# A change to a kernel

A Trainium2 kernel in raw Bass. Each change is traced through the code before it is run; then its result is given, and at the end why.

## The inputs

From the reference program:

~~~python
D_MODEL = 1024
BATCH = 1
SEQ = 256
DEPTH = 2
HG_HEADS = 4
HG_KDIM = 128
HG_VDIM = 128
HG_CHUNK = 64
ATT_GROUPS = ((128, 1), (512, 4), (2048, 16))
N_GROUPS = 3
ATT_HEADS = 4
ATT_DIM = 128
ROPE_THETA = 500000.0
ROPE_DIM = ATT_DIM // 4
D_FF = 4 * D_MODEL
EPS = 1e-6
HG_QK_W = HG_HEADS * HG_KDIM
HG_V_W = HG_HEADS * HG_VDIM
ATT_W = ATT_HEADS * ATT_DIM
ATT_QKV_W = 3 * N_GROUPS * ATT_W
SPLITS = (HG_QK_W, HG_QK_W, HG_V_W, HG_V_W, ATT_QKV_W, D_MODEL, D_MODEL)
N_IN = HG_QK_W + HG_QK_W + HG_V_W + HG_V_W + ATT_QKV_W + D_MODEL + D_MODEL
PLE_DIM = 256
HEAD_DIM = 64
DIFF_HEADS = 4
DIFF_QK = 2 * HEAD_DIM
DIFF_V = 2 * HEAD_DIM
FOX_HEADS = 4
FOX_DIM = HEAD_DIM
RET_HEADS = 4
RET_DIM = HEAD_DIM
WA = DIFF_HEADS * DIFF_V
WB = FOX_HEADS * FOX_DIM
WC = RET_HEADS * RET_DIM
MIX_WIDTH = WA + WB + WC
IN_SIZES = (DIFF_HEADS * DIFF_QK, DIFF_HEADS * DIFF_QK, WA, WB, WB, WB, FOX_HEADS, WC, WC, WC, WC)
IN_COLS = sum(IN_SIZES)
Q_BLOCK = 128
RET_CHUNK = 128
def setup_inputs(seed=0):
    out = dict(first_inputs(seed))
    for name, value in second_inputs(seed + 1).items():
        if name != "x":
            out[name + "_2"] = value
    return out
def setup_inputs(seed=0):
    import zlib
    import numpy as np
    out = dict(_drawn_inputs(seed))
    spreads = {}
    factors = {'ple_norm_2': 3.126, 'norm1_g': 3.14, 'hg_norm_g': 2.84, 'lambda_q2_2': 4.423}
    for name, (base, spread) in spreads.items():
        noise = np.random.default_rng([zlib.crc32(name.encode()), seed]).standard_normal(out[name].shape)
        drawn = base * np.exp(spread * noise) if base else spread * noise
        out[name] = __import__('jax').numpy.asarray(drawn.astype(out[name].dtype))
    for name, factor in factors.items():
        out[name] = (out[name] * factor).astype(out[name].dtype)
    return out
~~~

## The kernel

This version passes the check below. Parts that the changes do not touch are left out, as marked.

~~~python
import itertools
import numpy as np
import concourse.bass as bass
from concourse import mybir
from contextlib import ExitStack
F32 = mybir.dt.float32
F32R = mybir.dt.float32r
BF16 = mybir.dt.bfloat16
I8 = mybir.dt.int8
U32 = mybir.dt.uint32
ALU = mybir.AluOpType
ACT = mybir.ActivationFunctionType
AX = mybir.AxisListType
P = 128
T = 2
# ... lines 16 to 23 left out
class Sig:
# ... lines 25 to 27 left out
    def at(self, *key):
        return self.sem, self.place[key]
    def inc(self, *key):
        assert self.keys[self.n] == key, (self.sem.name, self.keys[self.n], key)
        self.n += 1
        return self.sem, 1
    def part(self, name):
        return Part(self, name)
# ... lines 36 to 38 left out
    def at(self, *key):
        return self.whole.at(self.name, *key)
    def inc(self, *key):
        return self.whole.inc(self.name, *key)
class Own:
    def __init__(self, sem):
        self.sem, self.n = sem, 0
    def inc(self):
        self.n += 1
        return self.sem, 1
    def now(self):
        return self.sem, self.n
# ... lines 51 to 54 left out
        self.side, self.flags, self.fine, self.second = [], set(), False, None
# ... lines 56 to 189 left out
def program(nc, dr, cf, cb, ci, out):
    ctx = ExitStack()
    with ctx:
# ... lines 193 to 196 left out
        def sig(name, *keys):
            if len(keys) == 1 and isinstance(keys[0], list):
                return Sig(sem("s_" + name), keys[0])
            return Sig(sem("s_" + name), itertools.product(*[range(k) if isinstance(k, int) else k for k in keys]))
# ... lines 201 to 220 left out
        sm = sb("sm", [P, 256])
# ... lines 222 to 225 left out
        BASE = sb("BASE", [P, 8])
# ... lines 227 to 308 left out
        LB, OMB, lt = sm[:, 0:4], sm[:, 4:8], sm[:, 8:32]
        ss, rs, r4 = sm[:, 32:34], sm[:, 34:36], sm[:, 40:44]
        NLAM, lp, LF = sm[:, 80:82], sm[:, 84:88], sm[:, 88:136]
        r8 = sm[:, 200:208].rearrange("p (t h) -> p t h", t=2)
        q2, r2, r1 = sm[:, 208:210], sm[:, 210:212], sm[:, 212:214]
        s4 = sm[:, 216:220].rearrange("p (t n) -> p t n", t=2)
        rows, gains_in = {}, []
        for l in range(2):
            for key, ap, n in ((("n1", l), dr["norm1_g"], 8), (("n2", l), dr["norm2_g"], 8), (("nm", l), dr["norm_mix_2"], 8),
                               (("nf", l), dr["norm_ffn_2"], 8), (("pn", l), dr["ple_norm_2"], 8),
# ... lines 319 to 352 left out
        TURNS += [(k, l) for l in range(2) for k in (("nm", "mx", "pt", "nf", "pn") if l else ("nm", "mx", "nf", "pt", "pn"))]
# ... lines 354 to 356 left out
        NORMS = [("n1", 0), ("n2", 0), ("n1", 1), ("n2", 1), ("nf", 0), ("pn", 0), ("nm", 1), ("nf", 1), ("pn", 1), ("last", 0),
# ... lines 358 to 361 left out
        roots = ([("n1", 0)] + states[0] + [("n2", 0), ("n1", 1)] + states[1] + [("n2", 1), ("two", 0), ("two", 1)] + tails[0]
                 + [("nf", 0), ("pn", 0), ("nm", 1)] + tails[1] + [("nf", 1), ("pn", 1), ("last", 0), ("last", 1)])
        rsd = sig("rsd", roots)
# ... lines 365 to 367 left out
                                                      ("o2", 1), ("pg", 1)) for j in range(2) for t in range(T)])
        gt, gcol, cst = sig("gt", 2), sig("gcol", 2), sig("cst", 1)
        bounds_v = sig("bounds_v", [("lba", 0), ("lbs", 0)])
        lba, lbe, lbs = bounds_v.part("lba"), sig("lbe", 1), bounds_v.part("lbs")
        HEADS = [0, 1, 4, 5, 6, 7, 8, 9]
        ev1 = sig("ev1", 2, 17, 2)
        hx = sig("hx", 2, HEADS, 2)
        rope, qkh, qkv = sig("rope", 2, HEADS[2:]), sig("qkh", 2, HEADS[2:]), sig("qkv", 2, HEADS[2:])
        hsg, hqv, hka, hkv = sig("hsg", 2, 2), sig("hqv", 2, 2), sig("hka", 2, 2), sig("hkv", 2)
        hs = sig("hs", [(l, li, b) for l in range(2) for li in range(9) for b in range(2 if li == 0 else 1)])
        hr, hax, hpv = sig("hr", 2, 8), sig("hax", 2), sig("hpv", 2, 2)
        hq_ = sig("hsq", [(b, l, t) for b in (1, 2) for l in range(2) for t in range(T)])
        hsq, dsq = hq_.part(1), hq_.part(2)
        hgd = sig("hgd", 2, 2)
        tasks = [(1, l, i) for l in range(2) for i in range(8)] + [(2, l, i) for l in range(2) for i in range(12)]
        att = [sig(x, tasks) for x in ("scored", "masked", "maxed", "exped", "turned", "copied", "valued")]
        (sc1, smk1, mx1, ex1, tr1a, pa1, pv1), (sc2, smk2, mx2, ex2, tr2, pa2, pv2) = ([x.part(b) for x in att] for b in (1, 2))
        tr1b, pd1 = (sig(x, [(l, i) for l in range(2) for i in range(4, 8)]) for x in ("tr1b", "pd1"))
        oad = sig("oad", 2, 2)
        zsa, zsb, bra, yy = sig("zsa", 2), sig("zsb", 2), sig("bra", 2, 2, 2), sig("yy", 2, 2, 2)
        MLP = [("m1", 0, n) for n in range(8)] + [("m1", 1, n) for n in range(8)] + [("m2", 0, n) for n in range(6)]
        mr, mu = sig("mr", [k + (t,) for k in MLP for t in range(T)]), sig("mu", [k + (t,) for k in MLP for t in range(T)])
        MLPR = [k + (r,) for k in MLP for r in range(1 if k == ("m2", 0, 5) else 2)]
        mt, mth, mtl = sig("mt", MLPR), sig("mth", MLPR), sig("mtl", MLPR)
        tg, n2q = sig("tg", 2), sig("n2q", 1)
        par_a, par_v = sig("par_a", [("lame", 0), ("rth", 0)]), sig("par_v", [("lama", 0), ("lamd", 0), ("rtl", 0)])
        (lame, rth), (lama, lamd, rtl) = (par_a.part(x) for x in ("lame", "rth")), (par_v.part(x) for x in ("lama", "lamd", "rtl"))
        e2 = sig("e2", 2, ("qkb", "vf", "qa", "ka", "va", "qkc", "vgc"), 2)
        H2X = ("qb", "kb", "qa", "ka", "qkc")
        hx2, q2h, q2v, rot2 = sig("hx2", 2, H2X, 2), sig("q2h", 2, H2X), sig("q2v", 2, H2X[:-1]), sig("rot2", 2, 2)
        rcp2, dp2 = sig("rcp2", 2, 12), sig("dp2", 2, range(4, 12))
        lfe, fz, fe, fl, lf, fxc, cum = sig("lfe", 2, 2), sig("fz", 2), sig("fe", 2), sig("fl", 2), sig("lf", 2), sig("fxc", 2), sig("cum", 2)
        dm, dn = sig("dm", 2, 12), sig("dn", 2, 2)
        rs2, rm2, rp2, rmu, rsq, ret = (sig("rs2", 2, 4), sig("rm2", 2, 4), sig("rp2", 2, 2), sig("rmu", 2), sig("rsq", 2),
                                        sig("ret", 2))
        pgs, pgm, fin = sig("pgs", 2, 2, 2), sig("pgm", 2, 2, 2), sig("fin", 2)
        fin_a, gf = sig("fin_a", 1), sig("gf", T)
# ... lines 405 to 411 stand in the diff
        zeroed, fold = sig("zeroed", 3), sig("fold", 2)
# ... lines 413 to 419 stand in the diff
        ya, yd, scm, sx = sig("ya", NE), sig("yd", NE), sig("scm", (NE - 1,), 2, 2), sig("sx", (NE - 1,), 2, 2)
        left = sig("left", 1)
        FN = FE // 512
        over_v, over_p = [], []
        for e in range(NE):
            over_v += [("sel", e), ("xg", e, 0), ("xg", e, 1), ("ptm", e)]
            over_p += [("gx", e, 0), ("gx", e, 1), ("pt", e)]
            for u in range(e * FN, e * FN + FN):
                over_v += [("h", u), ("hc", u)]
                over_p += [("w", 6 * u + k) for k in range(4)] + [("ht", u), ("w", 6 * u + 4), ("w", 6 * u + 5)]
            over_v += [("y", e)] + [("x", e, t, j) for t in range(T) for j in range(2)]
            over_p += [("sc", e, t, j) for t in range(T) for j in range(2)]
        over_v, over_p, f_sil = sig("over_v", over_v), sig("over_p", over_p), sig("over_a", NG1)
        f_sel, f_xg, f_ptm, f_h, f_hc, f_y, f_x = (over_v.part(x) for x in ("sel", "xg", "ptm", "h", "hc", "y", "x"))
        f_gx, f_pt, f_w, f_ht, f_sc = (over_p.part(x) for x in ("gx", "pt", "w", "ht", "sc"))
        def sync():
            sp = nc.sync
            xv = dr["x"][0].rearrange("(t p) d -> p t d", p=P)
            sp.dma_start(CF[:, 0:128], cf[:, 0:128]).then_inc(ld_i, 16)
            sp.dma_start(X[:, :, 0:512], xv[:, :, 0:512]).then_inc(ld_x, 16)
            sp.dma_start(X[:, :, 512:1024], xv[:, :, 512:1024]).then_inc(ld_y, 16)
            loads = iter(range(NP + 1))
            j = next(loads)
            for cut in range(NP + 1):
                if cut == first[("moe", "g", 1, 0)]:
                    sp.wait_ge(*cnt.at(0))
                    yield
                if cut == moe_end + 1:
                    yield
                    i = 0
                    for e in range(NE):
                        for n in range(FE // 512):
                            cs = slice(n * 512, n * 512 + 512)
                            src = [dr[w][0, e, kp * 512:kp * 512 + 512, cs].rearrange("(k p) n -> p k n", p=P)
                                   for w in ("moe_w_gate_2", "moe_w_up_2") for kp in range(2)]
                            src += [dr["moe_w_down_2"][0, e, n * 512 + kp * 256:n * 512 + kp * 256 + 256, :].rearrange(
                                "(k p) n -> p k n", p=P) for kp in range(2)]
# ... lines 457 to 501 left out
        def gpsimd():
            pool = nc.gpsimd
            own = Own(sem("p_step"))
            pool.memset(HALF[:, :], -0.5)
            pool.memset(BASE[:, :], float(np.exp(1.0))).then_inc(*own.inc())
            def half_of(o):
                return HALF[:, 0:8].rearrange("p (t h) -> p t h", t=2) if len(o.shape) == 3 else HALF[:, 0:o.shape[1]]
            def root(o, s, key, ready):
                pool.wait_ge(*ready)
                pool.tensor_scalar(o, s, EPS, None, ALU.add).then_inc(*own.inc())
                pool.wait_ge(*own.now())
                pool.tensor_tensor(o, o, half_of(o), ALU.pow).then_inc(*rsd.inc(*key))
            def state_roots(l):
                for t in range(T):
                    root(r4, r4, ("state", l, t), mean.at("state", l, t))
            root(rs, ss, ("n1", 0), ssq.at("n1", 0))
            state_roots(0)
            root(rs, ss, ("n2", 0), ssq.at("n2", 0))
            pool.wait_ge(*xadd.at("o1", 0, 1, 1))
            pool.memset(ZERO, 0.0).then_inc(*zeroed.inc(0))
            pool.wait_ge(*zeroed.at(0))
            for e in range(NE):
                pool.dma_start(rows_dr[e * P:e * P + P, :], ZERO).then_inc(d_zero, 16)
            root(rs, ss, ("n1", 1), ssq.at("n1", 1))
            state_roots(1)
            root(rs, ss, ("n2", 1), ssq.at("n2", 1))
            root(r1, ss, ("two", 0), n2q.at(0))
            root(r2, q2, ("two", 1), mean.at("two", 1))
            for l in range(2):
                pool.wait_ge(*fz.at(l))
                pool.tensor_tensor(LF[:, 16:24], BASE[:, :], LF[:, 16:24], ALU.pow).then_inc(*fe.inc(l))
                for t in range(T):
                    z4, p1, p2 = (x.rearrange("p (h d) -> p h d", h=8) for x in (ZT2[:, t, :], R1, R2))
                    A = rotA[:, t, :].unsqueeze(1).to_broadcast([P, 8, 64])
                    B = rotB[:, t, :].unsqueeze(1).to_broadcast([P, 8, 64])
                    pool.wait_ge(*e2.at(l, "qkc", t))
                    if t:
                        pool.wait_ge(*rot2.at(l, 0))
                    pool.tensor_tensor(p1, z4, A, ALU.mult)
                    pool.tensor_tensor(p2[:, :, 0:32], z4[:, :, 32:64], B[:, :, 0:32], ALU.mult)
                    pool.tensor_tensor(p2[:, :, 32:64], z4[:, :, 0:32], B[:, :, 32:64], ALU.mult).then_inc(*own.inc())
                    pool.wait_ge(*own.now())
                    pool.tensor_tensor(z4, p1, p2, ALU.add).then_inc(*rot2.inc(l, t))
                for t in range(T):
                    root(r4, r4, ("diff", l, t), mean.at("diff", l, t))
# ... lines 547 to 552 stand in the diff
            for t in range(T):
                for c in range(2):
                    pool.indirect_dma_start(rows_dr, bass.IndirectOffsetOnAxis(ap=IDX[c][:, t:t + 1], axis=0), XN[:, t, :], None,
                                            bounds_check=NE * P - 1, oob_is_err=False).then_inc(d_rows, 16)
            pool.wait_ge(d_rows, 64)
            for e in range(1, NE):
                if e > 1:
                    pool.wait_ge(*ya.at(e - 2))
                    pool.wait_ge(*yd.at(e - 2))
                    pool.dma_start(sums_dr[(e - 2) * P:(e - 1) * P, :], YE).then_inc(d_out, 16)
                    pool.wait_ge(d_out, 16 * (e - 1))
                pool.dma_start(YE, rows_dr[e * P:e * P + P, :]).then_inc(d_in, 16)
                pool.wait_ge(d_in, 16 * e)
            pool.wait_ge(*ya.at(NE - 2))
            pool.wait_ge(*yd.at(NE - 2))
            pool.dma_start(sums_dr[(NE - 2) * P:(NE - 1) * P, :], YE).then_inc(d_out, 16)
            for t in range(T):
                if t:
                    pool.wait_ge(*fold.at(t - 1))
                pool.memset(ar(2560, 2048), 0.0).then_inc(*zeroed.inc(1 + t))
                pool.wait_ge(*zeroed.at(1 + t))
                if t == 0:
                    pool.wait_ge(d_out, 16 * (NE - 1))
                for c in range(2):
                    pool.indirect_dma_start(YB[:, c, :], None, sums_dr, bass.IndirectOffsetOnAxis(ap=IDX[c][:, t:t + 1], axis=0),
                                            bounds_check=(NE - 1) * P - 1, oob_is_err=False).then_inc(d_back[t], 16)
            yield
            yield
            yield
            root(rs, ss, ("pn", 1), ssq.at("pn", 1))
            for t in range(T):
                o = rs[:, t:t + 1]
                pool.wait_ge(*ssq.at("last", t))
                pool.tensor_scalar(o, s4[:, t, 1:2], s4[:, t, 0:1], EPS, ALU.add, ALU.add).then_inc(*own.inc())
                pool.wait_ge(*own.now())
                pool.tensor_tensor(o, o, HALF[:, 0:1], ALU.pow).then_inc(*rsd.inc("last", t))
        def tensor():
# ... lines 590 to 1024 left out
            def experts():
# ... lines 1026 to 1030 left out
                half(("nf", 1), X, 1, (xadd.at("o2", 1, 1, 1), None))
# ... lines 1032 to 1057 left out
                def prep(e):
                    yield
                    for hf, bk in enumerate((7, 3)):
                        if (e, hf) == (0, 0):
                            pe.wait_ge(*gsel.at(e))
                            pe.wait_ge(*xnm.at(0))
# ... lines 1064 to 1251 left out
            for l in range(2):
# ... lines 1253 to 1316 left out
                for n in range(2):
# ... lines 1318 to 1321 left out
                    for t in range(T):
# ... lines 1323 to 1330 left out
                        if (n, t) == (1, 0):
                            half(("nf", l), X, 0, (xadd.at("o2", l, 0, 1), None))
                        free[bk + t] = xadd.at("o2", l, n, t)
                if l == 0:
                    lane.side.append(ple_turn())
                    mlp("m2", 0, FF2, ("nf", 0), None)
                else:
                    yield from experts()
# ... lines 1339 to 1373 left out
        def scalar():
# ... lines 1375 to 1386 left out
            def half(key, h, gains, hi=XTH, nch=4, b0=6):
                for r in range(nch // 2):
# ... lines 1389 to 1392 left out
                    else:
                        act.activation(hi[:, d0, :], pv[:, 0, :], ACT.Copy, scale=gains[2 * r])
                        act.activation(hi[:, d0 + 1, :], pv[:, 1, :], ACT.Copy, scale=gains[2 * r + 1]).then_inc(*xh.inc(*key, h, r))
            def gain4(key, h):
                return [gc(key, 4 * h + c) for c in range(4)]
            def norm(key, x0, x1):
                for t, x in enumerate((x0, x1)):
                    if x is not None:
                        act.wait_ge(*x)
                    m = act.activation(XN[:, t, :], X[:, t, :], ACT.Square, scale=D ** -0.5, accum_out=ss[:, t:t + 1])
                m.then_inc(*ssq.inc(*key))
            def gains():
                yield
                act.wait_ge(*lba.at(0))
                act.activation(lt[:, 12:20], lt[:, 4:12], ACT.Exp).then_inc(*lbe.inc(0))
            def head_task(l, g):
                for t in range(T):
                    act.wait_ge(*acc(("in1", l, g), t))
                    if (g, t) == (0, 0):
                        act.wait_ge(*rsd.at("n1", l))
                    act.mul(ZT[:, t, :], PS[:, 4 + t, :], rs[:, t:t + 1]).then_inc(*ev1.inc(l, g, t))
                yield
                for b in range(2):
# ... lines 1416 to 1419 left out
                    elif g == 1:
                        act.wait_ge(*hx.at(l, g, b))
                        act.activation(TOT[:, sl], PS[:, 6 + b, :], ACT.Sigmoid)
                        act.activation(HK[:, sl], PS[:, 6 + b, :], ACT.Sigmoid, scale=-1.0).then_inc(*hka.inc(l, b))
# ... lines 1424 to 1434 left out
            def hgrn(l):
# ... lines 1436 to 1439 left out
                for t in range(T):
# ... lines 1441 to 1443 left out
                    act.activation(SG[:, 0:512], PS[:, 2 + t, :], ACT.Square, scale=P ** -0.5).then_inc(*hsq.inc(l, t))
                    yield
                lane.flags.add(("hgrn", l))
            def plain(l, g, o, fn):
                for t in range(T):
                    act.wait_ge(*acc(("in1", l, g), t))
                    act.activation(o[t], PS[:, 4 + t, :], fn, scale=rs[:, t:t + 1]).then_inc(*ev1.inc(l, g, t))
            def attend1(l):
                def score(i):
                    b, t, h, nk = i % 2, i // 4, i % 4, 3 * P * (i // 4 + 1)
                    act.wait_ge(*mx1.at(l, i))
                    act.activation(SC[:, b, 0:nk], SC[:, b, 0:nk], ACT.Exp, scale=-1.0, bias=sm[:, 48 + 4 * b:49 + 4 * b],
                                   accum_out=sm[:, 64 + 4 * t + h:65 + 4 * t + h]).then_inc(*ex1.inc(l, i))
# ... lines 1457 to 1465 left out
            def mlp(s, l, F, nkey, start):
                key, ng = (s, l), -(-F // 512)
                for n in range(ng + 1):
                    w = min(512, F - n * 512)
                    if n < ng:
# ... lines 1471 to 1477 left out
                        for t in range(T):
                            act.wait_ge(*acc((key, kind, n), t))
                            if (n, t) == (0, 0):
                                act.wait_ge(*rsd.at(*nkey))
                            act.activation(HM[:, t, 0:w], PS[:, 4 + t, 0:w], fn, scale=rs[:, t:t + 1]).then_inc(*mr.inc(s, l, n, t))
# ... lines 1483 to 1497 left out
            def second_params():
# ... lines 1499 to 1501 left out
                act.activation(lp, lp, ACT.Exp).then_inc(*lame.inc(0))
# ... lines 1503 to 1567 left out
            def two_norms():
                half(("nm", 0), 1, gain4(("nm", 0), 1))
                for t in range(T):
                    act.wait_ge(*xadd.at("m1", 1, 1, 1))
                    act.activation(NJ[2 * t], X[:, t, :], ACT.Square, scale=D ** -0.5, accum_out=ss[:, t:t + 1])
                    m = act.activation(NJ[2 * t + 1], XN[:, t, :], ACT.Square, scale=D ** -0.5, accum_out=q2[:, t:t + 1])
                m.then_inc(*n2q.inc(0))
            def qk_task(l, name, to, rot=False):
                for t in range(T):
                    act.wait_ge(*acc(("in2", l, name), t))
                    act.mul(ZT2[:, t, :], PS[:, (2 if name == "qa" else 4) + t, :], rs[:, t:t + 1]).then_inc(*e2.inc(l, name, t))
# ... lines 1579 to 1589 left out
            def fox_gate(l):
                for t in range(T):
                    act.wait_ge(*acc(("in2", l, "vf"), t))
                    act.mul(VB[:, t, :], PS[:, 4 + t, 0:256], rs[:, t:t + 1]).then_inc(*e2.inc(l, "vf", t))
# ... lines 1594 to 1598 left out
            def qkb_task(l):
                for t in range(T):
                    act.wait_ge(*acc(("in2", l, "qkb"), t))
                    if t == 0:
                        act.wait_ge(*(rsd.at("nm", 1) if l else rs0.at(0)))
                    act.mul(QB[:, t, :, 0:64], PS[:, 2 + t, 0:256].rearrange("p (h d) -> p h d", h=4), rs[:, t:t + 1])
                    act.mul(KB[:, t, :, 0:64], PS[:, 2 + t, 256:512].rearrange("p (h d) -> p h d", h=4),
                            rs[:, t:t + 1]).then_inc(*e2.inc(l, "qkb", t))
# ... lines 1607 to 1614 left out
            def diff_norm(l, t):
# ... lines 1616 to 1618 left out
                act.activation(SQ, MIX[:, t, 0:512], ACT.Square, scale=P ** -0.5).then_inc(*dsq.inc(l, t))
# ... lines 1620 to 1622 left out
            def attend2(l):
                def ready(i):
                    return (("qkb", l) if i < 4 else ("ka", l)) in lane.flags
                def score(i):
                    b, w = i % 4, P * ((i // 2 if i < 4 else i // 4 - 1) + 1)
                    act.wait_ge(*mx2.at(l, i))
                    for j in range(2):
                        m = act.activation(SC3[:, b, j * w:j * w + w], SC3[:, b, j * w:j * w + w], ACT.Exp, scale=-1.0,
                                           bias=sm[:, 48 + 4 * b + j:49 + 4 * b + j], accum_out=sm2[:, 2 * b + j:2 * b + j + 1])
# ... lines 1632 to 1645 left out
                    if i == 7:
                        lane.side.append(diff_norm(l, 0))
                    if i == 11:
                        lane.side.insert(0, begin(diff_norm(l, 1)))
                return lane.soft(12, 2, False, ready, score, turn, value)
            def retention(l):
                for _ in range(3):
                    yield
                q3 = SQ.rearrange("p (t h d) -> p t h d", t=2, h=4)
                act.wait_ge(*rmu.at(l))
                act.activation(q3, MIX[:, :, 768:1024].rearrange("p t (h d) -> p t h d", h=4), ACT.Square,
                               scale=0.125).then_inc(*rsq.inc(l))
                yield
            def ple_turn():
                for _ in range(6):
                    yield
                half(("pt", 0), 0, [None] * 2, PTH, 2)
            def ple_product(j):
                act.wait_ge(*acc(("pp", 1), j))
                for t in range(T):
                    act.copy(PJ[t][j], PS[:, (4, 0)[j] + t, :]).then_inc(*pjd.inc(j, t))
            def begin(task):
                next(task)
                return task
            def put_va(l, t):
                act.wait_ge(*acc(("in2", l, "va"), t))
                act.mul(VA[:, t, :], PS[:, 4 + t, :], rs[:, t:t + 1]).then_inc(*e2.inc(l, "va", t))
            def put_vgc(l, t):
                act.wait_ge(*acc(("in2", l, "vgc"), t))
                act.mul(VC[:, t, :], PS[:, 4 + t, 0:256], rs[:, t:t + 1])
                act.activation(GC[:, t, :], PS[:, 4 + t, 256:512], ACT.Silu, scale=rs[:, t:t + 1]).then_inc(*e2.inc(l, "vgc", t))
            def experts():
                half(("nf", 1), 1, gain4(("nf", 1), 1))
                norm(("nf", 1), xadd.at("o2", 1, 1, 1), None)
                ple_product(0)
                act.wait_ge(*rsd.at("nf", 1))
                for t in range(T):
# ... lines 1683 to 1692 stand in the diff
                    for hf, bk in enumerate((7, 3)):
                        act.wait_ge(*gx.at(e, hf))
                        for c in range(4):
                            m = act.activation(XTH[:, 4 * hf + c, sl], PS[:, bk, c * P:c * P + P], ACT.Copy, scale=gc(("nf", 1), 4 * hf + c))
                        m.then_inc(*xgh.inc(e, hf))
                        if hf == 1:
                            lane.flags.add(("xg", e))
                        yield
                    if e == NE - 1:
                        yield
                def up1(kind, e, n):
                    for kp in range(2):
                        lane.take((("moe", kind, e, n), kp))
                        yield kp
                        lane.tick()
                def turn(i):
                    act.wait_ge(*et.at(i))
                    act.copy(HTH[:, :, 0:P], PS[:, 6, :].rearrange("p (c m) -> p c m", c=4)).then_inc(*eth.inc(i))
                def put_back(e):
                    act.wait_ge(*wdone.at(final[("moe", "d", e, FE // 512 - 1)]))
                    act.copy(YE[:, 0:512], PS[:, 0, :]).then_inc(*ya.inc(e))
                    yield
                    yield
                task = prep(0)
                while ("xg", 0) not in lane.flags:
                    next(task)
                lane.side.append(task)
                ple_product(1)
                act.wait_ge(*cnt.at(0))
                yield
                order = [(e, n) for e in range(NE) for n in range(FE // 512)]
                for i in range(NG1):
                    e, n = order[i]
                    if n == 0 and ("xg", e) not in lane.flags:
                        lane.drain()
                    for kp in up1("g", e, n):
                        if i and kp == 0:
# ... lines 1730 to 1755 left out
            for l in range(2):
# ... lines 1757 to 1807 left out
                for n in range(2):
                    lane.take((("out2", l, n), 1))
                    if n == 1:
                        half(("nf", l), 0, gain4(("nf", l), 0))
                if l == 0:
                    lane.side.append(ple_turn())
                    mlp("m2", 0, FF2, ("nf", 0), None)
                else:
                    yield from experts()
# ... lines 1817 to 1820 left out
                for n in range(2):
# ... lines 1822 to 1827 left out
                    for t in range(T):
                        act.wait_ge(*acc(("pg", 0, n), t))
                        if (n, t) == (0, 0):
                            act.wait_ge(*rsd.at("pn", 0))
                        act.activation(SGT[:, t, n * 512:n * 512 + 512], PS[:, 4 + t, :], ACT.Sigmoid,
                                       scale=rs[:, t:t + 1]).then_inc(*pgs.inc(0, n, t))
            def gate(n, t):
                act.wait_ge(*acc(("pg", 1, n), t))
                if (n, t) == (0, 0):
                    act.wait_ge(*rsd.at("pn", 1))
                act.activation(SGT[:, t, n * 512:n * 512 + 512], PS[:, (6, 0)[n] + t, :], ACT.Sigmoid,
                               scale=rs[:, t:t + 1]).then_inc(*pgs.inc(1, n, t))
            def squares(n, t):
                cs = slice(n * 512, n * 512 + 512)
                act.wait_ge(*xadd.at("pg", 1, n, t))
                m = act.activation(SGT[:, t, cs], X[:, t, cs], ACT.Square, scale=D ** -0.5, accum_out=s4[:, t, n:n + 1])
# ... lines 1844 to 1859 left out
            act.wait_ge(*rsd.at("last", 1))
            act.wait_ge(*gf.at(1))
            act.mul(XN[:, 1, 512:1024], XN[:, 1, 512:1024], rs[:, 1:2]).then_inc(*fin_a.inc(0))
            act.wait_ge(*fin_a.at(0))
            act.dma_start(out[0, P:2 * P, 512:1024], XN[:, 1, 512:1024]).then_inc(s_out, 16)
        def vector():
# ... lines 1866 to 1887 left out
            def gains():
# ... lines 1889 to 1893 left out
                dve.wait_ge(*own.now())
# ... lines 1895 to 1898 left out
                dve.wait_ge(*own.now())
                dve.reciprocal(lt[:, 20:24], lt[:, 20:24]).then_inc(*own.inc())
                dve.wait_ge(*own.now())
                dve.tensor_tensor(LB, lt[:, 16:20], lt[:, 20:24], ALU.mult).then_inc(*own.inc())
                dve.wait_ge(*own.now())
                dve.tensor_scalar(OMB, LB, -1.0, 1.0, ALU.mult, ALU.add).then_inc(*lbs.inc(0))
            def head_task(l, g):
# ... lines 1906 to 1908 left out
                if g >= 4:
# ... lines 1910 to 1917 left out
                    dve.wait_ge(*own.now())
# ... lines 1919 to 1943 left out
            def hgrn(l):
                dve.memset(AR[:, 12288:13312], 0.0).then_inc(*own.inc())
                tot, alt = TOT, TT
                for li, w in enumerate(LEVELS):
                    yield
                    dve.wait_ge(*own.now())
# ... lines 1950 to 1984 left out
                for t in range(T):
# ... lines 1986 to 1988 left out
                    dve.wait_ge(*rsd.at("state", l, t))
                    dve.tensor_tensor(g3, g3, r4.unsqueeze(2).to_broadcast([P, 4, P]), ALU.mult).then_inc(*own.inc())
                    dve.wait_ge(*own.now())
# ... lines 1992 to 1994 left out
            def attend1(l):
                def score(i):
                    t, b = i // 4, i % 2
                    n = 3 * P * (t + 1)
                    s2, mx = SC[:, b, 0:n], sm[:, 48 + 4 * b:49 + 4 * b]
# ... lines 2000 to 2015 left out
                def value(i):
                    t, h = i // 4, i % 4
                    if h == 3:
                        den, rden = sm[:, 64 + 4 * t:68 + 4 * t], sm[:, 72 + 4 * t:76 + 4 * t]
                        dve.wait_ge(*ex1.at(l, i))
                        dve.reciprocal(rden, den).then_inc(*own.inc())
                        dve.wait_ge(*own.now())
# ... lines 2023 to 2038 left out
            def mlp(s, l, F, nkey, start):
                key, ng = (s, l), -(-F // 512)
                for n in range(ng + 1):
                    w = min(512, F - n * 512)
                    if n < ng:
# ... lines 2044 to 2052 left out
                        for t in range(T):
# ... lines 2054 to 2057 left out
                            dve.scalar_tensor_tensor(out=hm_, in0=PS[:, 4 + t, 0:w], scalar=rs[:, t:t + 1], in1=hm_, op0=ALU.mult,
# ... lines 2059 to 2073 left out
            def second_params():
# ... lines 2075 to 2077 left out
                for l in range(2):
                    for j in range(2):
                        dve.tensor_tensor(LQ[:, l, 2 * j, :], LQ[:, l, 2 * j, :], LQ[:, l, 2 * j + 1, :], ALU.mult).then_inc(*own.inc())
                        dve.wait_ge(*own.now())
# ... lines 2082 to 2103 left out
            def two_norms():
# ... lines 2105 to 2107 left out
                dve.wait_ge(*rsd.at("two", 0))
                dve.tensor_tensor(q2, q2, r1, ALU.mult).then_inc(*own.inc())
                dve.wait_ge(*own.now())
                dve.tensor_tensor(q2, q2, r1, ALU.mult).then_inc(*mean.inc("two", 1))
                dve.wait_ge(*rsd.at("two", 1))
                dve.tensor_tensor(rs, r1, r2, ALU.mult).then_inc(*rs0.inc(0))
# ... lines 2114 to 2116 left out
            for l in range(2):
# ... lines 2118 to 2151 left out
                for n in range(2):
                    for _ in lane.up(("brb", l, n), 1):
                        pass
                    for t in range(T):
# ... lines 2156 to 2160 left out
                        dve.wait_ge(*own.now())
# ... lines 2162 to 2189 left out
            def fox_gate(l):
                x, y, z = LF[:, 0:8], LF[:, 8:16], LF[:, 16:24]
                for t in range(T):
# ... lines 2193 to 2195 left out
                    dve.scalar_tensor_tensor(out=LF[:, 4 * t:4 * t + 4], in0=PS[:, 4 + t, 256:260], scalar=rs[:, t:t + 1],
# ... lines 2197 to 2199 left out
                dve.wait_ge(*own.now())
# ... lines 2201 to 2203 left out
                dve.wait_ge(*own.now())
# ... lines 2205 to 2224 left out
            def diff_norm(l, t):
# ... lines 2226 to 2229 left out
                dve.wait_ge(*rsd.at("diff", l, t))
# ... lines 2231 to 2233 left out
            def attend2(l):
# ... lines 2235 to 2238 left out
                def score(i):
# ... lines 2240 to 2242 left out
                    mx = sm[:, 48 + 4 * b:50 + 4 * b]
# ... lines 2244 to 2256 left out
                def turn(i):
# ... lines 2258 to 2261 left out
                    m = dve.reciprocal(rd2, den)
                    if kind == "diff":
                        m.then_inc(*own.inc())
                        dve.wait_ge(*own.now())
# ... lines 2266 to 2287 left out
            def retention(l):
# ... lines 2289 to 2304 left out
                dve.wait_ge(*own.now())
                dve.tensor_scalar(r8, r8, 1.0 / 64, None, ALU.mult).then_inc(*own.inc())
                dve.wait_ge(*own.now())
# ... lines 2308 to 2311 left out
                dve.wait_ge(*rsd.at("ret", l, 0))
                dve.tensor_tensor(m3, m3, rb, ALU.mult).then_inc(*own.inc())
                dve.wait_ge(*own.now())
# ... lines 2315 to 2318 left out
                half(("pt", 0), 0, [None] * 2, PTH, PTL, 2)
            def begin(task):
                next(task)
                return task
            nfg = [gc(("nf", 1), c) for c in range(8)]
            def select(e, g, pc, slot, done):
                for t in range(T):
                    k = 8 * t + e
                    if g is not None:
                        m = dve.tensor_scalar(g[:, t, :], count, slot[:, k:k + 1], None, ALU.is_equal)
                    if pc is not None:
                        m = dve.tensor_scalar(pc[:, t, :], count, slot[:, k:k + 1], COMB[:, k:k + 1], ALU.is_equal, ALU.mult)
                m.then_inc(*done)
            def experts():
                half(("nf", 1), 1, gain4(("nf", 1), 1))
                dve.wait_ge(*rt.at(0))
                dve.tensor_copy(LT, PS[0:8, 6, 0:256]).then_inc(*lgt.inc(0))
                def te(ap):
                    return ap.rearrange("p (t e) -> p t e", t=2)
                lg = te(PS[:, 6, 256:272])
                mx, f8, oh, o1 = (te(sm[:, o:o + 16]) for o in (152, 168, 184, 228))
                d1, e1, w1, w2 = (sm[:, o:o + 2] for o in (246, 248, 250, 252))
                shape = [P, 2, 8]
                io = iota8.unsqueeze(1).to_broadcast(shape)
                dve.wait_ge(*rtt.at(0))
                for t in range(T):
                    m = dve.max(mx[:, t, :], lg[:, t, :])
                m.then_inc(*own.inc())
                dve.wait_ge(*own.now())
                for t in range(T):
                    m = dve.max_index(idx[:, t, :], mx[:, t, :], lg[:, t, :])
                m.then_inc(*own.inc())
                dve.wait_ge(*own.now())
                dve.tensor_copy(f8, idx[:, :, :]).then_inc(*own.inc())
                dve.wait_ge(*own.now())
                dve.tensor_tensor(o1, io, f8[:, :, 0:1].to_broadcast(shape), ALU.is_equal)
                dve.tensor_tensor(oh, io, f8[:, :, 1:2].to_broadcast(shape), ALU.is_equal).then_inc(*own.inc())
# ... lines 2356 to 2366 stand in the diff
                select(0, GPM, None, SLOT, gsel.inc(0))
                dve.tensor_scalar(SLOT2, SLOT, -128.0, None, ALU.add)
                dve.tensor_reduce(sm[:, 244:245], PS[:, 6, 16:24], AX.X, ALU.max).then_inc(*own.inc())
                dve.wait_ge(*own.now())
                dve.tensor_copy(CNT[:, :], sm[:, 244:245]).then_inc(*cnt.inc(0))
# ... lines 2372 to 2378 stand in the diff
                    dve.tensor_tensor(o2, oh, w2.unsqueeze(2).to_broadcast(shape), ALU.mult).then_inc(*own.inc())
                    dve.wait_ge(*own.now())
                    dve.tensor_tensor(te(COMB), te(COMB), o2, ALU.add).then_inc(*own.inc())
                    dve.wait_ge(*own.now())
                def places():
                    for c, one in enumerate((o1, oh)):
                        at, far, sl = te(sm[:, 136:152]), sm[:, 88 + 4 * c:90 + 4 * c], sm[:, 96 + 4 * c:98 + 4 * c]
                        dve.tensor_tensor(at, one, te(SLOT), ALU.mult).then_inc(*own.inc())
                        dve.wait_ge(*own.now())
                        dve.tensor_reduce(sl, at, AX.X, ALU.add).then_inc(*own.inc())
                        dve.wait_ge(*own.now())
                        dve.tensor_scalar(far, sl, float(P + 1), 4096.0, ALU.is_ge, ALU.mult)
                        dve.scalar_tensor_tensor(out=sl, in0=f8[:, :, c], scalar=float(P), in1=sl, op0=ALU.mult, op1=ALU.add).then_inc(*own.inc())
                        dve.wait_ge(*own.now())
                        dve.scalar_tensor_tensor(out=sl, in0=sl, scalar=-1.0, in1=far, op0=ALU.add, op1=ALU.add).then_inc(*own.inc())
                        dve.wait_ge(*own.now())
                        m = dve.tensor_copy(IDX[c][:, :], sl)
# ... lines 2396 to 2401 stand in the diff
                        m = dve.scalar_tensor_tensor(out=X[:, t, :], in0=YB[:, c, :], scalar=w[:, t:t + 1], in1=X[:, t, :],
                                                     op0=ALU.mult, op1=ALU.add)
                        if c == 0:
                            m.then_inc(*own.inc())
                            dve.wait_ge(*own.now())
                    m.then_inc(*fold.inc(t))
                def prep(e):
                    b = e % 2
                    sl = slice(b * P, b * P + P)
                    if e == NE - 1:
                        select(e, None, PCM, SLOT, gsel.inc(e))
                    yield
                    for hf, bk in enumerate((7, 3)):
                        dve.wait_ge(*xgh.at(e, hf))
                        for c in range(4):
                            cc = 4 * hf + c
                            m = dve.scalar_tensor_tensor(out=XTL[:, cc, sl], in0=PS[:, bk, c * P:c * P + P], scalar=nfg[cc],
                                                         in1=XTH[:, cc, sl].bitcast(F32), op0=ALU.mult, op1=ALU.subtract)
                        m.then_inc(*xgl.inc(e, hf))
# ... lines 2421 to 2430 stand in the diff
                        yield
                def up1(kind, e, n):
                    for kp in range(2):
                        lane.take((("moe", kind, e, n), kp))
                        yield kp
                        lane.tick()
                def turn(i):
                    dve.wait_ge(*eth.at(i))
                    dve.tensor_tensor(HTL[:, :, 0:P], PS[:, 6, :].rearrange("p (c m) -> p c m", c=4), HTH[:, :, 0:P].bitcast(F32),
                                      ALU.subtract).then_inc(*etl.inc(i))
                def put_back(e):
                    dve.wait_ge(*wdone.at(final[("moe", "d", e, FE // 512 - 1)]))
                    dve.tensor_copy(YE[:, 512:1024], PS[:, 1, :]).then_inc(*yd.inc(e))
                    yield
                    yield
                task = prep(0)
                while ("xg", 0) not in lane.flags:
                    next(task)
                lane.side.append(task)
                dve.wait_ge(*cnt.at(0))
                yield
                order = [(e, n) for e in range(NE) for n in range(FE // 512)]
                for i in range(NG1):
                    e, n = order[i]
                    if n == 0 and ("xg", e) not in lane.flags:
                        lane.drain()
                    for kp in up1("g", e, n):
                        if i and kp == 0:
                            turn(i - 1)
                    for kp in up1("u", e, n):
                        pass
# ... lines 2462 to 2467 stand in the diff
                        unfold(n // 2 - 1)
                    if i:
                        e, n = order[i - 1]
                        for _ in lane.down(("moe", "d", e, n), 2):
                            pass
                        if n == FE // 512 - 1:
                            lane.side.append(put_back(e))
                lane.drain()
                turn(NG1 - 1)
                yield
                fallback()
                yield
                lane.take((("moe", "d", NE - 1, FE // 512 - 1), 0))
                dve.wait_ge(*wdone.at(moe_end - 1))
                dve.tensor_copy(YE[:, 512:1024], PS[:, 1, :]).then_inc(*yd.inc(NE - 1))
                for j in range(2):
                    for t in range(T):
                        xo = X[:, t, j * 512:j * 512 + 512]
                        dve.wait_ge(*scm.at(NE - 1, j, t))
                        dve.tensor_tensor(xo, PS[:, (6, 0)[j] + t, :], xo, ALU.add).then_inc(*sx.inc(NE - 1, j, t))
                half(("pn", 1), 0, gain4(("pn", 1), 0))
                half(("pn", 1), 1, gain4(("pn", 1), 1), b0=0)
                lane.take((("moe", "d", NE - 1, FE // 512 - 1), 1))
            def fallback():
                dve.wait_ge(*wl.at(moe_end - 1, 1))
                for e in range(NE):
                    select(e, G2, PC2, SLOT2, f_sel.inc(e))
                    for hf in range(2):
                        dve.wait_ge(*f_gx.at(e, hf))
                        for c in range(4):
                            m = dve.tensor_scalar(XG2[:, 4 * hf + c, :], PS[:, 6 + hf, c * P:c * P + P], nfg[4 * hf + c], None, ALU.mult)
                        m.then_inc(*f_xg.inc(e, hf))
                    dve.wait_ge(*f_pt.at(e))
                    dve.tensor_copy(PT2, PS[:, 7, 0:256]).then_inc(*f_ptm.inc(e))
                    for n in range(FE // 512):
                        u = e * (FE // 512) + n
# ... lines 2504 to 2516 left out
            for l in range(2):
# ... lines 2518 to 2563 left out
                for n in range(2):
                    lane.take((("out2", l, n), 1))
                    for t in range(T):
                        if (n, t) == (1, 0):
                            half(("nf", l), 0, gain4(("nf", l), 0))
# ... lines 2569 to 2571 left out
                if l == 0:
                    lane.side.append(ple_turn())
                    mlp("m2", 0, FF2, ("nf", 0), None)
                else:
                    yield from experts()
# ... lines 2577 to 2615 left out
            for t in range(T):
# ... lines 2617 to 2619 left out
                dve.wait_ge(*rsd.at("last", t))
                dve.tensor_scalar(XN[:, t, 0:w], XN[:, t, 0:w], rs[:, t:t + 1], None, ALU.mult).then_inc(*fin.inc(t))
# ... lines 2622 to 2680 left out
def kernel(**inputs):
    from concourse import bacc as _bacc
    from concourse.bass_utils import run_bass_kernel_spmd as _run
# ... lines 2684 to 2697 left out
~~~

## The check

Each version is built for the chip and then run in the instruction-level simulator with its race detector on. The run must end, and the outputs must be finite and agree with the reference within bounds. A version can fail by a data race, a semaphore race, a deadlock, NaN or inf, wrong values, a read of memory that it has not written, or a refusal by the build. The simulator fills memory that was never written with NaN and refuses most reads of bytes that still belong to an earlier tile.

## Change 1, to the kernel above

~~~diff
--- before.py
+++ after.py
@@ -405,7 +405,7 @@
         NG1 = NE * (FE // 512)
         route_p = sig("route_p", [("rt", 0), ("rtt", 0), ("cntp", 0)])
         route_v = sig("route_v", [("lgt", 0), ("sel", 0), ("gd", 0), ("cnt", 0)])
-        route_a = sig("route_a", [("xnm", 0), ("ge", 0)])
+        ge = sig("ge", 1)
         rt, rtt, cntp = (route_p.part(x) for x in ("rt", "rtt", "cntp"))
         lgt, sel, gd, cnt = (route_v.part(x) for x in ("lgt", "sel", "gd", "cnt"))
         place = sig("place", 1)
@@ -413,7 +413,7 @@
         d_zero, d_rows, d_in, d_out = (sem(x) for x in ("d_zero", "d_rows", "d_in", "d_out"))
         d_back = [sem(f"d_back{t}") for t in range(T)]
         pjd = sig("pjd", 2, T)
-        xnm, ge = route_a.part("xnm"), route_a.part("ge")
+        xnm = sig("xnm", 1)
         gsel, gx, xgh, xgl, ptt, ptm = (sig("gsel", (0, NE - 1)), sig("gx", NE, 2), sig("xgh", NE, 2), sig("xgl", NE, 2),
                                         sig("ptt", (NE - 1,)), sig("ptm", (NE - 1,)))
         es, hm, et, eth, etl = (sig(x, NG1) for x in ("es", "hm", "et", "eth", "etl"))
@@ -547,6 +547,11 @@
                 root(r8, r8, ("ret", l, 0), mean.at("ret", l, 0))
                 for key in (("nf", 0), ("pn", 0), ("nm", 1)) if l == 0 else (("nf", 1),):
                     root(rs, ss, key, ssq.at(*key))
+            d1, e1 = sm[:, 246:248], sm[:, 248:250]
+            pool.wait_ge(*gd.at(0))
+            pool.tensor_tensor(d1, d1, rs, ALU.mult).then_inc(*own.inc())
+            pool.wait_ge(*own.now())
+            pool.tensor_tensor(e1, BASE[:, 0:2], d1, ALU.pow).then_inc(*ge.inc(0))
             pool.wait_ge(d_zero, 16 * NE)
             pool.wait_ge(*xnm.at(0))
             pool.wait_ge(*place.at(0))
@@ -1683,10 +1688,6 @@
                     m = act.mul(XN[:, t, :], X[:, t, :], rs[:, t:t + 1])
                 m.then_inc(*xnm.inc(0))
                 lane.take((("pp", 1), 0))
-                act.wait_ge(*gd.at(0))
-                for t in range(T):
-                    m = act.activation(sm[:, 248 + t:249 + t], sm[:, 246 + t:247 + t], ACT.Exp, scale=rs[:, t:t + 1])
-                m.then_inc(*ge.inc(0))
                 def prep(e):
                     sl = slice((e % 2) * P, (e % 2) * P + P)
                     yield
@@ -2356,11 +2357,6 @@
                 dve.wait_ge(*own.now())
                 dve.tensor_tensor(te(SEL), o1, oh, ALU.add).then_inc(*sel.inc(0))
                 dve.tensor_tensor(d1, mx[:, :, 1], mx[:, :, 0], ALU.subtract).then_inc(*gd.inc(0))
-                dve.wait_ge(*ge.at(0))
-                dve.tensor_scalar(w1, e1, 1.0, None, ALU.add).then_inc(*own.inc())
-                dve.wait_ge(*own.now())
-                dve.reciprocal(w1, w1).then_inc(*own.inc())
-                own_w1 = own.now()
                 dve.wait_ge(*cntp.at(0))
                 dve.tensor_tensor(SLOT, PS[:, 6, 0:16], SEL, ALU.mult).then_inc(*own.inc())
                 dve.wait_ge(*own.now())
@@ -2372,7 +2368,11 @@
                 lane.take((("pp", 1), 0))
                 def shares():
                     o2 = te(sm[:, 136:152])
-                    dve.wait_ge(*own_w1)
+                    dve.wait_ge(*ge.at(0))
+                    dve.tensor_scalar(w1, e1, 1.0, None, ALU.add).then_inc(*own.inc())
+                    dve.wait_ge(*own.now())
+                    dve.reciprocal(w1, w1).then_inc(*own.inc())
+                    dve.wait_ge(*own.now())
                     dve.tensor_tensor(w2, e1, w1, ALU.mult)
                     dve.tensor_tensor(te(COMB), o1, w1.unsqueeze(2).to_broadcast(shape), ALU.mult).then_inc(*own.inc())
                     dve.wait_ge(*own.now())
@@ -2396,6 +2396,8 @@
                         if c == 0:
                             yield
                     m.then_inc(*place.inc(0))
+                    yield
+                    shares()
                 def unfold(t):
                     dve.wait_ge(d_back[t], 32)
                     for c, w in enumerate((w1, w2)):
@@ -2421,10 +2423,6 @@
                         if hf == 1:
                             lane.flags.add(("xg", e))
                         yield
-                    if e == 0:
-                        shares()
-                        yield
-                        yield from places()
                     if e == NE - 1:
                         dve.wait_ge(*ptt.at(e))
                         dve.tensor_copy(PTM, PS[:, 7, 0:256]).then_inc(*ptm.inc(e))
@@ -2462,6 +2460,8 @@
                     dve.wait_ge(*es.at(i))
                     dve.wait_ge(*wdone.at(final[("moe", "u", e, n)]))
                     dve.tensor_tensor(HX[:, i % 2, :], PS[:, 5, :], HX[:, i % 2, :], ALU.mult).then_inc(*hm.inc(i))
+                    if i == 0:
+                        lane.side.append(places())
                     if n == 2 and e + 1 < NE:
                         lane.side.append(prep(e + 1))
                     if e == NE - 1 and n in (3, 5):
~~~

### Trace

**Step 1. The hunks.**
1. `route_a` is dropped and `ge = sig("ge", 1)` stands alone.
2. `xnm = sig("xnm", 1)` stands alone, so there is one semaphore more in all.
3. Pool gains a wait on `gd`, an in-place multiply of `d1` (`sm[:, 246:248]`) by `rs` (`sm[:, 34:36]`), and a power into `e1` (`sm[:, 248:250]`) that increments `ge`.
4. ACT loses its wait on `gd` and the two `Exp` activations.
5. DVE loses its wait on `ge`, `w1 = e1 + 1`, the reciprocal and `own_w1`.
6. `shares()` gains those lines.
7. `places()` gains a `yield` and a call of `shares()` after `place.inc(0)`.
8. `prep(0)` loses `shares()` and `places()`.
9. The main loop appends `places()` to `lane.side` at `i == 0`.

**Step 2. Semaphore keys.** Do the new names match their uses? `sig("ge", 1)` and `sig("xnm", 1)` each produce the single key `(0,)`. ACT calls `xnm.inc(0)` and Pool calls `ge.inc(0)`, once each. Keeping both in one `Sig` would have put two engines on one counter; the split avoids that, so each wait at 1 has one increment behind it. One more semaphore counts against the 256 on the core, of which some are reserved, and the total cannot be formed from the printed lines.

**Step 3. Operands and arithmetic.** `d1`, `e1` and `rs` are `[P, 2]`, and `BASE[:, 0:2]` is `[P, 2]`. All are in SBUF, so Pool's lack of a PSUM port does not matter. `BASE` holds e, written at the start and covered by `own` in the first `root`. The old value was exp(rs·d1); the new one is e raised to d1·rs, column t with column t. Since d1 is second maximum minus first, it is at most 0 and the result lies in (0, 1]. Values agree up to rounding.

**Step 4. `d1` and `e1` on Pool.** Who writes `d1` before Pool reads it? DVE does: `dve.tensor_tensor(d1, mx[:, :, 1], mx[:, :, 0], ALU.subtract).then_inc(*gd.inc(0))`. Pool has `pool.wait_ge(*gd.at(0))`, so that read is ordered. The product is written in place with `own.inc()`, and `pool.wait_ge(*own.now())` stands before the power. That closes the in-place pair.

**Step 5. `rs` on Pool.** Who writes `rs`, and what orders the new read after it? For l = 1 the loop runs `root(rs, ss, ("nf", 1), ssq.at("nf", 1))`. Its last instruction is `pool.tensor_tensor(o, o, half_of(o), ALU.pow).then_inc(*rsd.inc(*key))` with o = `rs`. It increments `rsd`, not `own`. The next Pool lines are the wait on `gd`, then `pool.tensor_tensor(d1, d1, rs, ALU.mult)`. No `pool.wait_ge(*rsd.at("nf", 1))` stands between, and `own.now()` comes only after the multiply.

**Step 6. Can `gd` carry the order indirectly?** That needs DVE, before `gd`, to have waited on something after `rsd("nf", 1)`. DVE's printed chain is `half(("nf", 1), 1, ...)`, `rt.at(0)`, the copy to `LT`, `rtt.at(0)`, the two maxima, the indices, the one-hots, then `d1`. None waits on `rsd`.

On PE, `rt` comes from a product of the transposed X: `half(("nf", 1), X, 1, (xadd.at("o2", 1, 1, 1), None))`. It reads X itself, not the normalised rows, which is why the gap is multiplied by `rs` afterwards. ACT's part of that is `half(("nf", 1), 1, ...)`, ahead of `norm(...)` and of `act.wait_ge(*rsd.at("nf", 1))`. What ACT signals after that wait is `xnm`, and PE's printed wait on `xnm` is in `prep(0)`, after `gsel`, which DVE increments after `gd`. PE lines 1032 to 1057 are left out, so an extra wait there cannot be excluded. On what is printed, `gd` can be met with no dependence on the `nf` root.

**Step 7. Does Pool's own queue order the pair?** The Trainium skill says a Pool instruction's completion gates whoever waits on its semaphore and does not hold back the next Pool instruction. Each core starts the next one after its own share, and the stated stale read concerns partitions written by another core. Here both instructions are elementwise on the same partitions, so silicon may well return the right value. The skill gives no promise of visibility for that case.

The kernel orders every such printed pair explicitly: `root` waits on `own` between add and power over the same columns, and the rotation waits on `rot2.at(l, 0)` before rewriting `R1` and `R2`. The pow's write and the multiply's read of `sm[:, 34:36]` have no semaphore between them. The old ACT code had this order from `act.wait_ge(*rsd.at("nf", 1))`. This suspicion stays open as an unordered read after write.

**Step 8. DVE without its wait on `ge`.** What went with it? `w1` is first read in `shares()`, now after `dve.wait_ge(*ge.at(0))`, the add, an `own` wait, the reciprocal and another `own` wait. `w2` has its readers in `unfold`, after later `own` waits. `SLOT` needs `SEL`, which PE consumed before `cntp`; DVE waits on `cntp`. What memory `GPM` shares is not printed.

**Step 9. `places()` as a side task.** It is appended at i = 0. Its trips are c = 0, a yield, c = 1, `place.inc(0)`, a yield, then `shares()`. `o2` reuses `sm[:, 136:152]`, last read by the reduce into `sl`, which an `own` wait follows. `COMB` is first needed by `select(NE - 1, None, PCM, ...)` in `prep(NE - 1)`, appended when e = NE - 2 at n = 2. `places` was appended long before, and `unfold` runs only at e = NE - 1. The order of writes holds.

**Step 10. Deadlock.** Could Pool and DVE wait on each other? Pool increments `ge` needing only `gd` and earlier work, then waits on `place`. DVE increments `place` before it waits on `ge` inside `shares()`. ACT no longer waits on `gd`, and its wait on `cnt` needs nothing from Pool's new lines. PE's gather waits on `xnm` and `gsel`, both produced early. No cycle appears.

**Step 11. Weighing.** Values, lifetimes and waits between engines hold. The open fault is Pool reading `rs` straight after its own pow wrote it, with only `gd` in between, on every schedule. The race detector is expected to report it. The remaining doubts are whether the detector counts in-order Pool elementwise work on the same partitions as ordered, and whether an unseen PE wait closes the chain. The forecast is a data race on `sm[:, 34:36]`.

Verdict before the run: it fails with a data race (chance of passing: 27 in 100).

### Result

The version failed with a data race.

~~~text
RaceCondition: Single-core race (core 0)
READ(sm) without proper synchronization with prior op WRITE(sm) which is Pool instruction #74, but this READ is only synchronized with Pool instructions through #73.
Prior Instruction I-757 :  PL TensorTensor wait:S[p_step]>=25 out=[dt.float32@sm_set+34:[[256, 128], [1, 2]]] in=[dt.float32@sm_set+34:[[256, 128], [1, 2]], dt.float32@HALF_set:[[8, 128], [1, 2]]] op=AluOpType.pow  update:S[s_rsd]++1
Current Instruction I-759 :  PL TensorTensor wait:S[s_route_v]>=3 out=[dt.float32@sm_set+246:[[256, 128], [1, 2]]] in=[dt.float32@sm_set+246:[[256, 128], [1, 2]], dt.float32@sm_set+34:[[256, 128], [1, 2]]] op=AluOpType.mult  update:S[p_step]++1
~~~

## Trying a fix

Step 5 found it: the WRITE, I-757, is the `pow` of `root` for `("nf", 1)` on `sm` columns 34 to 35, Pool #74, updating `s_rsd`; the READ, I-759, waits only on `s_route_v` at 3 (`gd`). Pool is known finished through #73, so a wait on `rsd` is owed.

~~~diff
--- before.py
+++ after.py
@@ -549,4 +549,5 @@
                     root(rs, ss, key, ssq.at(*key))
             d1, e1 = sm[:, 246:248], sm[:, 248:250]
+            pool.wait_ge(*rsd.at("nf", 1))
             pool.wait_ge(*gd.at(0))
             pool.tensor_tensor(d1, d1, rs, ALU.mult).then_inc(*own.inc())
~~~

The wait names the increment carried by the `pow` itself, so the multiply then reads a finished `rs`. Pool issued that `pow` earlier in its own queue, so the wait cannot close a cycle, and it adds no semaphore. The remaining risk is a second fault that the first hid: DVE lost its wait on `ge`, which had also ordered it after ACT, and `places()` moved into the side list. A pass is likelier than not. Chance of passing: 76 in 100.

The patched version passed the check.

The run confirms that the added wait closes the race, and that the moved `shares()` and `places()` pass with it; it was a simulator run, not one on a chip. The patch cures the fault and gives up no part of the change. In the forecast, "DVE lost its wait on `ge`" is not exact: `dve.wait_ge(*ge.at(0))` now stands in `shares()`; its earlier place is lost, and Pool, not ACT, now increments `ge`.

## Why change 1 failed

The rule comes from the message: for the checker, queue order on Pool does not order a read after a write; a wait that covers the write's completion does. `gd` cannot stand in for it, because no printed DVE wait before `gd.inc(0)` depends on the root for `("nf", 1)`.

Before the change the reader was ACT, and `act.wait_ge(*rsd.at("nf", 1))` protected it.

Whether a chip would be harmed is unclear (not run). Both instructions cover the same 128 partitions, so each core reads what it wrote itself.

The trace in hindsight. The forecast of the trace was right, by the right cause. Step 5 decided it, and step 6 tested the indirect route and found none in the printed lines.

Step 8 is incomplete: `w2` is also read inside `shares()`, where an `own` wait does precede it.

Step 6 left PE lines 1032 to 1057 open, and the message settles that no hidden wait closes the chain. Step 11's doubt about in-order elementwise work on the same partitions is settled for the checker only. The patched version supports steps 8 to 10. In step 7 the wait on `rot2.at(l, 0)` is no example of an ordered read after a write: it guards a write after a read, and the rotation's read of `R1` and `R2` is guarded by its `own` wait.

To carry over. When a computation moves to the engine that produces its operand, check that the old consumer's wait moves too: here a Pool read right after a Pool write still needed a wait that covers the write's completion, either directly or through a chain of waits.
